# A change to a kernel

A Trainium2 kernel in Tile. Each change is traced through the code before it is run; then its result is given, and at the end why.

## The inputs

From the reference program:

~~~python
D_MODEL = 1024
BATCH = 1
SEQ = 512
DEPTH = 1
MEM_LEN = 256
HG_HEADS = 4
HG_KEY_DIM = 128
HG_VAL_DIM = 128
HG_CHUNK = 64
HG_QK = HG_HEADS * HG_KEY_DIM
HG_V = HG_HEADS * HG_VAL_DIM
SB_HEADS = 8
SB_HEAD_DIM = 64
SB_W = SB_HEADS * SB_HEAD_DIM
SB_BLOCK = 128
XA_HEADS = 4
XA_HEAD_DIM = D_MODEL // XA_HEADS
XA_W = XA_HEADS * XA_HEAD_DIM
N_GROUPS = 4
EXPERTS_PER_GROUP = 4
N_EXPERTS = N_GROUPS * EXPERTS_PER_GROUP
TOP_K_INNER = 2
EXPERT_FF = 512
IN_SPLITS = (HG_QK, HG_QK, HG_V, HG_V, SB_W, SB_W, SB_W, D_MODEL, D_MODEL)
N_IN = HG_QK * 2 + HG_V * 2 + SB_W * 3 + D_MODEL * 2
LN_EPS = 1e-5
RMS_EPS = 1e-6
DN_ALPHA = (2 * DEPTH) ** 0.25
DN_BETA = (8 * DEPTH) ** -0.25
kernel_name = "hybrid_hgrn2_stickbreaking_hmoe_deepnorm"
_drawn_inputs = setup_inputs
def setup_inputs(seed: int = 0) -> dict:
    key = jax.random.key(seed)
    ks = jax.random.split(key, 32)
    f32 = jnp.float32
    def nrm(k, shape, scale):
        return jax.random.normal(k, shape, f32) * scale
    def gain(k, shape):
        return jnp.ones(shape, f32) + 0.02 * jax.random.normal(k, shape, f32)
    return {
        "x": nrm(ks[0], (BATCH, SEQ, D_MODEL), 1.0),
        "mem": nrm(ks[1], (BATCH, MEM_LEN, D_MODEL), 1.0),
        "ln_in_g": gain(ks[2], (D_MODEL,)),
        "ln_in_b": nrm(ks[3], (D_MODEL,), 0.02),
        "w_in": nrm(ks[4], (DEPTH, D_MODEL, N_IN), D_MODEL ** -0.5),
        "hg_lb_logits": nrm(ks[5], (DEPTH + 1, HG_QK), 0.1),
        "hg_norm_g": gain(ks[6], (DEPTH, HG_VAL_DIM)),
        "w_branch_a": nrm(ks[7], (DEPTH, HG_V, D_MODEL), HG_V ** -0.5 * DN_BETA),
        "w_branch_b": nrm(ks[8], (DEPTH, SB_W, D_MODEL), SB_W ** -0.5 * DN_BETA),
        "w_mix_out": nrm(ks[9], (DEPTH, D_MODEL, D_MODEL), D_MODEL ** -0.5 * DN_BETA),
        "ln1_g": gain(ks[10], (DEPTH, D_MODEL)),
        "ln1_b": nrm(ks[11], (DEPTH, D_MODEL), 0.02),
        "xa_wq": nrm(ks[12], (DEPTH, D_MODEL, XA_W), D_MODEL ** -0.5),
        "xa_wk": nrm(ks[13], (DEPTH, D_MODEL, XA_W), D_MODEL ** -0.5),
        "xa_wv": nrm(ks[14], (DEPTH, D_MODEL, XA_W), D_MODEL ** -0.5 * DN_BETA),
        "xa_wo": nrm(ks[15], (DEPTH, XA_W, D_MODEL), XA_W ** -0.5 * DN_BETA),
        "ln2_g": gain(ks[16], (DEPTH, D_MODEL)),
        "ln2_b": nrm(ks[17], (DEPTH, D_MODEL), 0.02),
        "router_wg": nrm(ks[18], (DEPTH, D_MODEL, N_GROUPS), D_MODEL ** -0.5),
        "router_bg": nrm(ks[19], (DEPTH, N_GROUPS), 0.01),
        "router_we": nrm(ks[20], (DEPTH, D_MODEL, N_EXPERTS), D_MODEL ** -0.5),
        "router_be": nrm(ks[21], (DEPTH, N_EXPERTS), 0.01),
        "moe_w1": nrm(ks[22], (DEPTH, N_EXPERTS, D_MODEL, EXPERT_FF), D_MODEL ** -0.5),
        "moe_w3": nrm(ks[23], (DEPTH, N_EXPERTS, D_MODEL, EXPERT_FF), D_MODEL ** -0.5),
        "moe_w2": nrm(ks[24], (DEPTH, N_EXPERTS, EXPERT_FF, D_MODEL), EXPERT_FF ** -0.5 * DN_BETA),
        "ln3_g": gain(ks[25], (DEPTH, D_MODEL)),
        "ln3_b": nrm(ks[26], (DEPTH, D_MODEL), 0.02),
    }
def setup_inputs(seed=0):
    import zlib
    import numpy as np
    out = dict(_drawn_inputs(seed))
    spreads = {}
    factors = {'hg_lb_logits': 4.735,
     'hg_norm_g': 27.669,
     'router_bg': 22.019,
     'router_be': 34.094,
     'ln3_g': 21.811,
     'ln3_b': 21.869}
    for name, (base, spread) in spreads.items():
        noise = np.random.default_rng([zlib.crc32(name.encode()), seed]).standard_normal(out[name].shape)
        drawn = base * np.exp(spread * noise) if base else spread * noise
        out[name] = __import__('jax').numpy.asarray(drawn.astype(out[name].dtype))
    for name, factor in factors.items():
        out[name] = (out[name] * factor).astype(out[name].dtype)
    return out
~~~

## The kernel

This version passes the check below. Parts that the changes do not touch are left out, as marked.

~~~python
from contextlib import ExitStack
import concourse.bass as bass
import concourse.tile as tile
from concourse import mybir
from concourse._compat import with_exitstack
F32 = mybir.dt.float32
F32R = mybir.dt.float32r
BF = mybir.dt.bfloat16
I8 = mybir.dt.int8
I32 = mybir.dt.int32
AF = mybir.ActivationFunctionType
ALU = mybir.AluOpType
AX = mybir.AxisListType
P = 128
T = 512
NT = 4
# ... lines 17 to 56 stand in the diff
                router_wg, router_bg, router_we, router_be, moe_w1, moe_w3, moe_w2, ln3_g, ln3_b, out,
                dbg=None, stop=None):
    nc = tc.nc
    ctx.enter_context(tc.manual_schedule())
    pp = ctx.enter_context(tc.tile_pool(name="pp", bufs=1))
    ps = ctx.enter_context(tc.tile_pool(name="ps", bufs=4, space=bass.MemoryType.PSUM))
    def tap(name, ap):
        if dbg and name in dbg:
            nc.sync.dma_start(dbg[name], ap)
# ... lines 66 to 72 stand in the diff
    q_i, q_f, q_q, q_g, q_qs, q_ks, q_vs = (block(w_in, c, 8) for c in (1024, 512, 0, 1536, 2048, 2560, 3072))
    q_ga = [block(w_in, c, 8) for c in (3584, 4096)]
    q_ba = [block(w_branch_a, c, 4) for c in (0, 512)]
    q_gb = [block(w_in, c, 8) for c in (4608, 5120)]
    q_bb = [block(w_branch_b, c, 4) for c in (0, 512)]
    q_mix, q_k = ([block(w, c, 8) for c in (0, 512)] for w in (w_mix_out, xa_wk))
    q_v = [block(xa_wv, 0, 8)]
    q_xq = [block(xa_wq, c, 8) for c in (0, 512)]
    q_v.append(block(xa_wv, 512, 8))
    q_wo = [block(xa_wo, c, 8) for c in (0, 512)]
    q_w1, q_w3, q_w2 = {}, {}, {}
    for e in range(17):
        if e < 16:
            q_w1[e], q_w3[e] = block(moe_w1[0, e], 0, 8), block(moe_w3[0, e], 0, 8)
        if e > 0:
            q_w2[e - 1] = [W.add(moe_w2[0, e - 1, k * P:(k + 1) * P].rearrange("(k p) n -> p k n", p=P))
                           for k in range(4)]
    def acc():
        return ps.tile([P, 512], F32, tag="acc", name=nc.get_next_instruction_name() + "_acc")
    def msp():
        return ps.tile([P, 512], F32, tag="ms", name=nc.get_next_instruction_name() + "_ms")
    def slot(i, shape, dt=F32, name=None):
        return pp.tile(shape, dt, tag=f"slot{i}", name=name)
    def work(name, shape, dt=F32, bufs=2):
        return pp.tile(shape, dt, tag=name, bufs=bufs, name=nc.get_next_instruction_name() + name)
    xres = pp.tile([P, NT, D], F32, name="xres")
    nc.sync.dma_start(xres[:, 0], x[0:P])
    gb_row = slot(4, [1, 2, D], name="gb_row")
    nc.scalar.dma_start(gb_row[:, 0], ln_in_g.unsqueeze(0))
    nc.scalar.dma_start(gb_row[:, 1], ln_in_b.unsqueeze(0))
    nc.scalar.dma_start(xres[:, 1], x[P:2 * P])
    ones = pp.tile([1, P], F32, name="ones")
    nc.vector.memset(ones, 1.0)
    gb_in = pp.tile([P, 2, D], F32, tag="gb", name="gb_in")
    for i in range(4):
        a = ps.tile([P, 512], F32, tag="acc", name=f"gbacc{i}")
        nc.tensor.matmul(a, ones, gb_row.rearrange("p a d -> p (a d)")[:, i * 512:(i + 1) * 512], start=True, stop=True)
        nc.scalar.copy(gb_in[:, i // 2, (i % 2) * 512:(i % 2 + 1) * 512], a)
    def row_bcast(ap, n):
        return bass.AP(tensor=ap.tensor, offset=ap.offset, ap=[[0, P], [1, n]])
    def load_gb(g, b):
        t = pp.tile([P, 2, D], F32, tag="gb", name=nc.get_next_instruction_name() + "gb")
# ... lines 115 to 122 stand in the diff
    nc.gpsimd.memset(ident, 1.0)
    nc.gpsimd.affine_select(ident, ident, pattern=[[-1, P]], compare_op=ALU.is_equal, fill=0.0, base=0,
                            channel_multiplier=1)
    mhalf = pp.tile([P, 16], F32, name="mhalf")
    nc.gpsimd.memset(mhalf, -0.5)
    lbl = pp.tile([P, 2, 4], F32, name="lbl")
    for r in range(2):
        nc.gpsimd.dma_start(lbl[:, r], hg_lb_logits[r].rearrange("(h p) -> p h", p=P))
    normg = pp.tile([P, P], F32, name="normg")
    nc.gpsimd.dma_start(normg, row_bcast(hg_norm_g, P))
    masks = pp.tile([P, 7, 64], I8, name="masks")
    nc.gpsimd.memset(masks, 1)
    for lv in range(7):
# ... lines 136 to 138 left out
        nc.gpsimd.affine_select(mk, mk, pattern=[[-2 * m, nb], [0, m]], compare_op=ALU.is_ge, fill=0.0, base=0,
                                channel_multiplier=1)
        nc.gpsimd.affine_select(mk, mk, pattern=[[2 * m, nb], [0, m]], compare_op=ALU.is_gt, fill=0.0, base=m,
                                channel_multiplier=-1)
    def mm3(o, lh, ll, rh, rl, start, stop):
        nc.tensor.matmul(o, lh, rh, start=start, stop=False)
        nc.tensor.matmul(o, lh, rl, start=False, stop=False)
        nc.tensor.matmul(o, ll, rh, start=False, stop=stop)
    def split(hi, lo, src):
        nc.scalar.copy(hi, src)
        nc.vector.tensor_tensor(lo, src, hi.bitcast(F32), op=ALU.subtract)
    side = []
    def tick(n=1.0):
        for s in list(side):
            s[1] -= n
            while s[1] <= 0:
                try:
                    s[1] += next(s[0]) or 1
# ... lines 157 to 164 stand in the diff
    def rsqrt(o, v):
        nc.gpsimd.tensor_tensor(o, v, mhalf[:, :v.shape[-1]], op=ALU.pow)
    def layer_norm(xt, gb):
        st = work("bnst", [P, 2, 6])
        for i in range(2):
            nc.vector.bn_stats(st[:, i], xt[:, i * 512:(i + 1) * 512])
        mv = work("bnmv", [P, 4])
        nc.vector.bn_aggr(mv[:, 0:2], st.rearrange("p a b -> p (a b)"))
        nc.vector.tensor_scalar(mv[:, 2:3], mv[:, 1:2], 1e-5, None, op0=ALU.add)
        rsqrt(mv[:, 3:4], mv[:, 2:3])
        nc.vector.scalar_tensor_tensor(xt, xt, mv[:, 0:1], gb[:, 0], op0=ALU.subtract, op1=ALU.mult)
        nc.vector.scalar_tensor_tensor(xt, xt, mv[:, 3:4], gb[:, 1], op0=ALU.mult, op1=ALU.add)
    def transposed(xt, hi, lo, t, nk=8):
        for q in range(nk // 4):
            p = msp()
            for i in range(4):
# ... lines 181 to 212 stand in the diff
            wh, wl = W.get(j)
            for m, a in enumerate(accs):
                for kk in range(2):
                    k = 2 * qi + kk
                    mm3(a[:, :n], wh[:, kk, m * P:(m + 1) * P], wl[:, kk, m * P:(m + 1) * P], xh(k), xl(k), k == 0,
                        k == 2 * len(qs) - 1)
# ... lines 219 to 224 stand in the diff
        return lambda k, t: ts[k // 4][:, k % 4, t * P:(t + 1) * P]
    def rows(ts):
        return lambda k: ts[k // 4][:, k % 4]
    V = slot(4, [P, NT, 512], name="hgV")
    def start_tile(t):
        transposed(xres[:, t], hTh, hTl, t)
# ... lines 231 to 237 stand in the diff
    lbm = pp.tile([P, 4], F32, name="lbm")
    nc.vector.tensor_tensor(lbm, lbl[:, 0], lbl[:, 1], op=ALU.max)
    nc.vector.tensor_tensor(lbl, lbl, lbm[:, None, :].to_broadcast([P, 2, 4]), op=ALU.subtract)
    nc.scalar.activation(lbl, lbl, AF.Exp)
    nc.vector.tensor_tensor(lbm, lbl[:, 0], lbl[:, 1], op=ALU.add)
    nc.vector.reciprocal(lbm, lbm)
    nc.vector.tensor_tensor(lb[:, 0:4], lbl[:, 0], lbm, op=ALU.mult)
    nc.vector.tensor_scalar(lb[:, 4:8], lb[:, 0:4], -1.0, 1.0, op0=ALU.mult, op1=ALU.add)
    FF = slot(5, [P, 4, T], name="hgF")
    K = slot(7, [P, 4, T], name="hgK")
    Q = slot(8, [P, 4, T], name="hgQ")
    ST = slot(9, [P, 4, 4, P], name="hgST")
    def ev_f(h, a):
        sg = work("w2k", [P, T], bufs=7)
        nc.scalar.activation(sg, a, AF.Sigmoid)
        nc.vector.tensor_scalar(FF[:, h], sg, lb[:, 4 + h:5 + h], lb[:, h:h + 1], op0=ALU.mult, op1=ALU.add)
        nc.vector.tensor_scalar(K[:, h], FF[:, h], -1.0, 1.0, op0=ALU.mult, op1=ALU.add)
    trans(q_f, rows(hTh), rows(hTl), ev_f)
    trans(q_q, rows(hTh), rows(hTl), lambda h, a: nc.scalar.copy(Q[:, h], a))
    tap("F", FF)
# ... lines 258 to 370 left out
    def stick():
        items = [(pr, e, b) for pr in range(4) for e in range(2) for b in range(4)]
        AT, wts, o = {}, {}, {}
        def weights(pr, e, b):
            es = slice(64 * e, 64 * e + 64)
# ... lines 376 to 384 left out
            nc.gpsimd.affine_select(kp[:, d], kp[:, d], pattern=[[-1, P]], compare_op=ALU.is_gt, fill=1.0,
                                    base=0, channel_multiplier=1)
            nc.gpsimd.affine_select(be[:, d], be[:, d], pattern=[[-1, P]], compare_op=ALU.is_gt, fill=0.0,
                                    base=0, channel_multiplier=1)
# ... lines 389 to 402 left out
        def values(pr, e):
            h = 2 * pr + e
            es = slice(64 * e, 64 * e + 64)
# ... lines 406 to 424 left out
    for cb in range(2):
# ... lines 426 to 428 left out
    for cb in range(2):
# ... lines 430 to 433 left out
    mTh = [slot(i, [P, 4, T], F32R, name=f"mTh{i}") for i in (4, 11)]
    mTl = [slot(i, [P, 4, T], F32R, name=f"mTl{i}") for i in (7, 12)]
    memt = slot(0, [P, 2, D], name="memt")
    nc.gpsimd.dma_start(memt, mem.rearrange("(t p) d -> p t d", p=P))
    for cb in range(2):
        def ev_b(m, a):
            g = gt[cb][:, m]
            nc.vector.tensor_tensor(g, g, a, op=ALU.mult)
            nc.vector.tensor_tensor(g, g, Y[cb][:, m], op=ALU.add)
            split(mTh[cb][:, m], mTl[cb][:, m], g)
        trans(q_bb[cb], lambda k: oTb_h[:, k], lambda k: oTb_l[:, k], ev_b)
    tap("m", mTh[0].bitcast(F32))
    gb1 = load_gb(ln1_g, ln1_b)
    def residual(cb):
        def ev(t, a):
            s = xres[:, t, cb * 512:(cb + 1) * 512]
            nc.vector.scalar_tensor_tensor(s, s, ALPHA, a, op0=ALU.mult, op1=ALU.add)
        return ev
    meTh = slot(9, [P, 8, 256], F32R, name="meTh")
    meTl = slot(10, [P, 8, 256], F32R, name="meTl")
    def mem_side():
        yield 4
        for t in range(2):
            transposed(memt[:, t], [meTh[:, 0:4], meTh[:, 4:8]], [meTl[:, 0:4], meTl[:, 4:8]], t)
            yield 2
# ... lines 459 to 468 stand in the diff
    VXh = slot(13, [P, 2, D], F32R, name="VXh")
    VXl = slot(8, [P, 2, D], F32R, name="VXl")
    x1h = [slot(i, [P, 4, T], F32R, name=f"x1h{i}") for i in (0, 1)]
    x1l = [slot(i, [P, 4, T], F32R, name=f"x1l{i}") for i in (2, 3)]
    def x1_side():
        yield 8
        for t in range(NT):
            transposed(xres[:, t], x1h, x1l, t)
            yield 4
    begin(x1_side())
    for cb in range(2):
        trans(q_k[cb], lambda k: meTh[:, k], lambda k: meTl[:, k],
              lambda m, a: split(KXh[:, 4 * cb + m], KXl[:, 4 * cb + m], a), n=256)
    def project_v(cb):
        cs = slice(cb * 512, (cb + 1) * 512)
        natural(q_v[cb], lambda k, t: meTh[:, k, t * P:(t + 1) * P], lambda k, t: meTl[:, k, t * P:(t + 1) * P],
                lambda t, a: split(VXh[:, t, cs], VXl[:, t, cs], a), tiles=range(2))
    project_v(0)
    finish()
    gb2 = load_gb(ln2_g, ln2_b)
# ... lines 489 to 497 left out
    def scores(h):
        pt = [msp(), msp()]
        for tp in range(2):
# ... lines 501 to 506 left out
            mx = work("xamx", [P, 8], bufs=4)
# ... lines 508 to 510 left out
            for u in range(2):
                us = slice(u * 256, (u + 1) * 256)
                nc.scalar.activation(ex[:, us], s[:, us], AF.Exp, bias=mx[:, 2 + u:3 + u], scale=1.0 / 16,
                                     accum_out=mx[:, 4 + u:5 + u])
# ... lines 515 to 525 left out
        for mc in range(2):
            hi = work("w2k", [P, T], F32R, bufs=7)
            lo = work("w2k", [P, T], F32R, bufs=7)
            split(hi, lo, pt[mc])
            PT[h].append((hi, lo))
        yield 2
    def attend(h):
        oX[h] = slot((4, 7, 11, 12)[h], [P, 2, 2, T], F32R, name=f"oX{h}")
        for vc in range(2):
            o = msp()
            c0 = h * 256 + vc * P
            for mc in range(2):
                mm3(o, VXh[:, mc, c0:c0 + P], VXl[:, mc, c0:c0 + P], *PT[h][mc], mc == 0, mc == 1)
            split(oX[h][:, 0, vc], oX[h][:, 1, vc], o)
            yield 1
    def cross(heads):
        for h in heads:
            yield from scores(h)
            yield from attend(h)
    project_q(0)
    begin(cross((0, 1)))
    project_q(1)
    finish()
    def cross2():
# ... lines 550 to 565 stand in the diff
        n = 1
        for d in shape:
            n *= d
        w = n if dt != BF else n // 2
        t = m13[:, used[0]:used[0] + w]
        used[0] += w
        t = t if dt == F32 else t.bitcast(dt)
        names = "abc"[:len(shape)]
        if len(shape) == 1:
            return t
        return t.rearrange(f"p ({' '.join(names)}) -> p {' '.join(names)}", **{n: d for n, d in zip(names, shape)})
    wr = take([8, 20], F32)
    nc.gpsimd.dma_start(wr[:, :, 0:4], router_wg[0].rearrange("(k p) n -> p k n", p=P))
    nc.gpsimd.dma_start(wr[:, :, 4:20], router_we[0].rearrange("(k p) n -> p k n", p=P))
    rbias = take([20], F32)
    nc.gpsimd.dma_start(rbias[:, 0:4], row_bcast(router_bg, 4))
    nc.gpsimd.dma_start(rbias[:, 4:20], row_bcast(router_be, 16))
# ... lines 583 to 589 stand in the diff
    nc.gpsimd.memset(ones_b, 1.0)
    tri_b = take([P], BF)
    nc.gpsimd.memset(tri_b, 1.0)
    nc.gpsimd.affine_select(tri_b, tri_b, pattern=[[1, P]], compare_op=ALU.is_gt, fill=0.0, base=0,
                            channel_multiplier=-1)
    cols_b = take([NT, 16, 8], BF)
    nc.gpsimd.iota(cols_b[:, :, :, 0], pattern=[[0, NT], [0, 16]], base=0, channel_multiplier=1,
# ... lines 597 to 606 stand in the diff
    M12 = take([NT, 2, NE], F32)
    Mb = take([NT, NE], BF)
    pm = take([NT, NE], F32)
    rt = {}
    def route_in(t):
        nc.gpsimd.dma_start(x2d[t * P:(t + 1) * P], xres[:, t])
        for q in range(2):
            p = msp()
# ... lines 615 to 715 stand in the diff
    def turn_in(e):
        t = xgT[e % 2]
        for q in range(2):
            p = msp()
# ... lines 720 to 738 stand in the diff
        a = up(e, q_w1[e])
        sl = work("w2k", [P, T], bufs=7)
        nc.scalar.activation(sl, a, AF.Silu)
        b = up(e, q_w3[e])
        nc.vector.tensor_tensor(sl, sl, b, op=ALU.mult)
        return sl
    def turn_hidden(e, h):
        p = msp()
        for i in range(4):
            nc.tensor.transpose(p[:, i * P:(i + 1) * P], h[:, i * P:(i + 1) * P], ident)
        hT[e] = (work("w2k", [P, T], F32R, bufs=7), work("w2k", [P, T], F32R, bufs=7))
        split(*hT[e], p)
    def down(e):
        a = [acc(), acc()]
        hh, hl = hT.pop(e)
        for k, j in enumerate(q_w2[e]):
            wh, wl = W.get(j)
            for n in range(2):
# ... lines 757 to 769 stand in the diff
    blk = take([4, NE, 3])
    ev, bv, fl, cum = (blk[:, i] for i in range(4))
    nc.gpsimd.iota(ev, pattern=[[1, NE], [0, 3]], base=0, channel_multiplier=0, allow_small_or_imprecise_dtypes=True)
    nc.gpsimd.iota(bv, pattern=[[0, NE], [P, 3]], base=P, channel_multiplier=0, allow_small_or_imprecise_dtypes=True)
    nth = take([8])
    nc.gpsimd.iota(nth, pattern=[[1, 8]], base=1, channel_multiplier=0, allow_small_or_imprecise_dtypes=True)
    listed = take([2, 8])
    more = take([10], I32)
    def list_blocks():
        p = msp()
        for t in range(NT):
            nc.tensor.matmul(p[:, 0:NE], ones_b, Mb[:, t], start=t == 0, stop=t == NT - 1)
        cnt = work("rtL", [P, NE])
        nc.vector.tensor_copy(cnt, p[:, 0:NE])
        nc.vector.tensor_tensor(fl, cnt[:, :, None].to_broadcast([P, NE, 3]), bv, op=ALU.is_gt)
        f1, c1 = fl.rearrange("p a b -> p (a b)"), cum.rearrange("p a b -> p (a b)")
        nc.vector.tensor_tensor_scan(c1, f1, f1, 0.0, ALU.add, ALU.bypass)
        nc.vector.tensor_copy(more[:, 8:9], c1[:, 47:48])
        w = work("w2k", [P, 8, 48], bufs=7)
        hit = work("w2k", [P, 8, 48], bufs=7)
        nc.vector.tensor_tensor(hit, c1[:, None, :].to_broadcast([P, 8, 48]),
                                nth[:, :, None].to_broadcast([P, 8, 48]), op=ALU.is_equal)
        nc.vector.tensor_tensor(hit, hit, f1[:, None, :].to_broadcast([P, 8, 48]), op=ALU.mult)
        for i, v in enumerate((ev, bv)):
            nc.vector.tensor_tensor(w, hit, v.rearrange("p a b -> p (a b)")[:, None, :].to_broadcast([P, 8, 48]),
                                    op=ALU.mult)
            nc.vector.tensor_reduce(listed[:, i], w, op=ALU.add, axis=AX.X)
# ... lines 797 to 801 left out
    def one_block():
        nc.vector.tensor_copy(more[:, 0:1], listed[:, 0, 0:1])
        e = nc.sync.value_load(more[0:1, 0:1], min_val=0, max_val=NE - 1)
        eq = pp.tile([P, NE], F32, name="ob_eq", tag="rtL", bufs=2)
        nc.vector.tensor_scalar(eq, iota16, listed[:, 0, 0:1], None, op0=ALU.is_equal)
        s12 = slot(12, [P, 2, D], name="ob12")
        xo, xoT = s12[:, 0], s12[:, 1]
        t3 = work("w2k", [P, NT, 8, NE], bufs=7)
# ... lines 810 to 816 stand in the diff
                                eq[:, None, None, :].to_broadcast([P, NT, 8, NE]), op=ALU.mult)
        nc.vector.tensor_reduce(po[:, 16:48].rearrange("p (t c) -> p t c", c=8), t3, op=ALU.add, axis=AX.X)
        cb = work("oh2", [P, NT, 8], BF, bufs=1)
        nc.vector.tensor_copy(cb, po[:, 16:48].rearrange("p (t c) -> p t c", c=8))
        oh = work("sbk", [P, NT, P], BF)
# ... lines 822 to 831 stand in the diff
                                     bounds_check=T - 1, oob_is_err=False)
        for q in range(2):
            p = msp()
            for i in range(4):
                nc.tensor.transpose(p[:, i * P:(i + 1) * P], xo[:, (4 * q + i) * P:(4 * q + i + 1) * P], ident)
# ... lines 837 to 843 stand in the diff
            nc.sync.dma_start(w.rearrange("p (k n) -> p k n", n=src.shape[-1]), src)
            return w
        def dyn(w, r0, r1):
            return w[0, bass.ds(e, 1), r0:r1].rearrange("e (k p) n -> p (e k) n", p=P)
        hs = []
# ... lines 849 to 855 stand in the diff
                                     stop=k == 7)
            hs.append(a)
        h = work("w2k", [P, T], bufs=7)
        nc.scalar.activation(h, hs[0], AF.Silu)
        nc.vector.tensor_tensor(h, h, hs[1], op=ALU.mult)
        p = msp()
        for i in range(4):
            nc.tensor.transpose(p[:, i * P:(i + 1) * P], h[:, i * P:(i + 1) * P], ident)
        ht = work("w2k", [P, T], bufs=7)
# ... lines 865 to 877 stand in the diff
    for e in range(NE):
        if e == 2:
            list_blocks()
# ... lines 881 to 883 left out
        if e + 1 < NE:
# ... lines 885 to 888 left out
        if e + 2 < NE:
            gather(e + 2)
    down(NE - 1)
    gb3 = load_gb(ln3_g, ln3_b)
    for t in range(NT):
        y = slot((0, 1, 2, 3)[t], [P, 2, D], name=f"yt{t}")
        nc.sync.dma_start(y, yd.rearrange("(r n) d -> n r d", r=2)[t * P:(t + 1) * P])
        nc.vector.scalar_tensor_tensor(xres[:, t], xres[:, t], ALPHA, y[:, 0], op0=ALU.mult, op1=ALU.add)
        nc.vector.tensor_tensor(xres[:, t], xres[:, t], y[:, 1], op=ALU.add)
        layer_norm(xres[:, t], gb3)
        nc.scalar.dma_start(out[t * P:(t + 1) * P], xres[:, t])
# ... lines 900 to 903 left out
def kernel(**inputs):
# ... lines 905 to 911 left out
    for name in _INS:
        a = _np.ascontiguousarray(inputs[name])
        arrays[f"in_{name}_dram"] = a
        args.append(nc.dram_tensor(f"in_{name}_dram", a.shape, _mybir.dt.from_np(a.dtype), kind="ExternalInput").ap())
    for i, (shape, dtype) in enumerate(_OUTS):
        dt = _mybir.dt.from_np(_np.dtype(dtype))
        args.append(nc.dram_tensor(f"out_{i}_dram", shape, dt, kind="ExternalOutput").ap())
# ... lines 919 to 923 left out
~~~

## The check

Each version is built for the chip and then run in the instruction-level simulator with its race detector on. The run must end, and the outputs must be finite and agree with the reference within bounds. A version can fail by a data race, a semaphore race, a deadlock, NaN or inf, wrong values, a read of memory that it has not written, or a refusal by the build. The simulator fills memory that was never written with NaN and refuses most reads of bytes that still belong to an earlier tile. Tile gives a tile its slot at its first write; tiles of one tag take their slots in the order in which the code first writes them, while other ready work may be reordered; a deadlock over slots is found when the kernel is built.

## Change 1, to the kernel above

~~~diff
--- before.py
+++ after.py
@@ -17,40 +17,48 @@
 D = 1024
 ALPHA = 2.0 ** 0.25
 class Weights:
-    def __init__(self, nc, pool, ahead):
-        self.nc, self.pool, self.ahead = nc, pool, ahead
-        self.src, self.free, self.raw, self.parts = [], [], {}, {}
+    def __init__(self, nc, ahead):
+        self.nc, self.ahead = nc, ahead
+        self.src, self.raw_free, self.raw, self.parts = [], [], {}, {}
+        self.out_free, self.placed, self.own = [], {}, {}
         self.loaded = self.split = 0
     def add(self, ap):
         self.src.append(ap)
         return len(self.src) - 1
-    def buffers(self, bufs):
-        self.free += bufs
+    def buffers(self, raw=(), out=()):
+        self.raw_free += raw
+        self.out_free += out
         self.load()
     def load(self):
-        while self.free and self.loaded < len(self.src):
-            ap, buf = self.src[self.loaded], self.free.pop(0)
-            t = buf() if callable(buf) else buf
-            n = ap.shape[-1]
-            self.nc.sync.dma_start(t.rearrange("p (k n) -> p k n", n=n), ap)
-            self.raw[self.loaded] = (t, buf)
+        while self.raw_free and self.loaded < len(self.src):
+            ap, buf = self.src[self.loaded], self.raw_free.pop(0)
+            self.nc.sync.dma_start(buf.rearrange("p (k n) -> p k n", n=ap.shape[-1]), ap)
+            self.raw[self.loaded] = buf
             self.loaded += 1
     def prepare(self, upto):
         while self.split <= min(upto, len(self.src) - 1):
             j = self.split
-            raw, buf = self.raw.pop(j)
-            hi = self.pool.tile([P, 1024], F32R, tag="whi", bufs=4, name=f"whi{j}")
-            lo = self.pool.tile([P, 1024], F32R, tag="wlo", bufs=4, name=f"wlo{j}")
+            if j in self.placed:
+                hi, lo = self.placed[j]
+            elif self.out_free:
+                hi, lo = self.own[j] = self.out_free.pop(0)
+            else:
+                return
+            raw = self.raw.pop(j)
             self.nc.scalar.copy(hi, raw)
             self.nc.vector.tensor_tensor(lo, raw, hi.bitcast(F32), op=ALU.subtract)
             n = self.src[j].shape[-1]
             self.parts[j] = tuple(a.rearrange("p (k n) -> p k n", n=n) for a in (hi, lo))
             self.split += 1
-            self.free.append(buf)
+            self.raw_free.append(raw)
             self.load()
-    def get(self, j, last=None):
-        self.prepare(j + self.ahead if last is None else min(j + self.ahead, last))
+    def get(self, j):
+        self.prepare(j + self.ahead)
         return self.parts[j]
+    def done(self, j):
+        del self.parts[j]
+        if j in self.own:
+            self.out_free.append(self.own.pop(j))
 @with_exitstack
 def tile_kernel(ctx, tc, x, mem, ln_in_g, ln_in_b, w_in, hg_lb_logits, hg_norm_g, w_branch_a, w_branch_b,
                 w_mix_out, ln1_g, ln1_b, xa_wq, xa_wk, xa_wv, xa_wo, ln2_g, ln2_b,
@@ -66,7 +74,7 @@
     x, mem, out = x[0], mem[0], out[0]
     w_in, w_branch_a, w_branch_b, w_mix_out = w_in[0], w_branch_a[0], w_branch_b[0], w_mix_out[0]
     xa_wq, xa_wk, xa_wv, xa_wo = xa_wq[0], xa_wk[0], xa_wv[0], xa_wo[0]
-    W = Weights(nc, pp, 2)
+    W = Weights(nc, 2)
     def block(w, c0, nk):
         return [W.add(w[2 * q * P:(2 * q + 2) * P, c0:c0 + 512].rearrange("(k p) n -> p k n", p=P))
                 for q in range(nk // 2)]
@@ -115,8 +123,9 @@
         nc.gpsimd.dma_start(t[:, 0], row_bcast(g, D))
         nc.gpsimd.dma_start(t[:, 1], row_bcast(b, D))
         return t
-    W.buffers([(lambda i=i: pp.tile([P, 1024], F32, tag=f"raw{i}", name=nc.get_next_instruction_name() + "raw"))
-               for i in range(4)])
+    raws = pp.tile([P, 4, 1024], F32, name="raws")
+    outs = pp.tile([P, 4, 2, 1024], F32R, name="outs")
+    W.buffers([raws[:, i] for i in range(4)], [(outs[:, i, 0], outs[:, i, 1]) for i in range(4)])
     for t in (2, 3):
         nc.scalar.dma_start(xres[:, t], x[t * P:(t + 1) * P])
     ident = pp.tile([P, P], F32, name="ident")
@@ -157,8 +166,8 @@
                 except StopIteration:
                     side.remove(s)
                     break
-    def begin(gen):
-        side.append([gen, 0])
+    def begin(gen, wait=0):
+        side.append([gen, wait])
     def finish(gen=None):
         while side:
             tick()
@@ -181,32 +190,33 @@
                 nc.tensor.transpose(p[:, i * P:(i + 1) * P], xt[:, (4 * q + i) * P:(4 * q + i + 1) * P], ident)
             pv = p.rearrange("p (k n) -> p k n", n=P)
             split(hi[q][:, :, t * P:(t + 1) * P], lo[q][:, :, t * P:(t + 1) * P], pv)
-    def natural(qs, xh, xl, evac, tiles=range(NT), major=False, before=None):
-        if major:
-            for t in tiles:
-                if before:
-                    before(t)
-                a = acc()
-                for qi, j in enumerate(qs):
-                    wh, wl = W.get(j, None if t == tiles[-1] else qs[-1])
-                    for kk in range(2):
-                        k = 2 * qi + kk
-                        mm3(a, xh(k, t), xl(k, t), wh[:, kk], wl[:, kk], k == 0, k == 2 * len(qs) - 1)
-                    if j != qs[-1]:
-                        tick()
-                evac(t, a)
-                tick()
-            return
+    def piece(a, qi, qn, w, xh, xl, nk=2):
+        for kk in range(nk):
+            k = nk * qi + kk
+            mm3(a, xh(k), xl(k), w[0][:, kk], w[1][:, kk], k == 0, k == nk * qn - 1)
+    def natural(qs, xh, xl, evac, tiles=range(NT)):
         accs = [acc() for t in tiles]
         for qi, j in enumerate(qs):
-            wh, wl = W.get(j)
+            w = W.get(j)
             for t, a in zip(tiles, accs):
-                for kk in range(2):
-                    k = 2 * qi + kk
-                    mm3(a, xh(k, t), xl(k, t), wh[:, kk], wl[:, kk], k == 0, k == 2 * len(qs) - 1)
+                piece(a, qi, len(qs), w, lambda k: xh(k, t), lambda k: xl(k, t))
                 if j == qs[-1]:
                     evac(t, a)
                 tick()
+            W.done(j)
+    def natural_major(qss, xh, xl, evac, before=None):
+        for t in range(NT):
+            if before:
+                before(t)
+            for c, qs in enumerate(qss):
+                a = acc()
+                for qi, j in enumerate(qs):
+                    piece(a, qi, len(qs), W.get(j), lambda k: xh(k, t), lambda k: xl(k, t))
+                    if t == NT - 1:
+                        W.done(j)
+                    if j == qs[-1]:
+                        evac(c, t, a)
+                    tick()
     def trans(qs, xh, xl, evac, n=T):
         accs = [acc() for m in range(4)]
         for qi, j in enumerate(qs):
@@ -219,6 +229,7 @@
                 if j == qs[-1]:
                     evac(m, a[:, :n])
                 tick()
+            W.done(j)
     hTh = [slot(i, [P, 4, T], F32R, name=f"hTh{i}") for i in (0, 1)]
     hTl = [slot(i + 2, [P, 4, T], F32R, name=f"hTl{i}") for i in (0, 1)]
     def cols(ts):
@@ -231,7 +242,7 @@
         if t + 1 < NT:
             layer_norm(xres[:, t + 1], gb_in)
     layer_norm(xres[:, 0], gb_in)
-    natural(q_i, cols(hTh), cols(hTl), lambda t, a: nc.scalar.copy(V[:, t], a), major=True, before=start_tile)
+    natural_major([q_i], cols(hTh), cols(hTl), lambda c, t, a: nc.scalar.copy(V[:, t], a), before=start_tile)
     tap("h", xres)
     tap("V", V)
     lb = pp.tile([P, 8], F32, name="lb")
@@ -459,10 +470,10 @@
     begin(mem_side())
     natural(q_mix[0], cols(mTh), cols(mTl), residual(0))
     finish()
-    def ev_mix1(t, a):
+    def ev_mix1(c, t, a):
         residual(1)(t, a)
         layer_norm(xres[:, t], gb1)
-    natural(q_mix[1], cols(mTh), cols(mTl), ev_mix1, major=True)
+    natural_major([q_mix[1]], cols(mTh), cols(mTl), ev_mix1)
     tap("x1", xres)
     KXh = slot(5, [P, 8, 256], F32R, name="KXh")
     KXl = slot(6, [P, 8, 256], F32R, name="KXl")
@@ -550,16 +561,17 @@
         yield from scores(2)
         yield from scores(3)
     begin(cross2())
+    for i, j in enumerate(q_wo[0]):
+        w = slot(i, [P, 2, 1024], F32R, name=f"wo{i}")
+        W.placed[j] = (w[:, 0], w[:, 1])
     project_v(1)
     begin(attend(2))
     finish()
     begin(attend(3))
     finish()
     tap("oX", oX[0].bitcast(F32))
-    ring = [slot(i, [P, 2, D], name=f"ring{i}") for i in (0, 1, 2, 3, 5, 6, 9, 10)]
     def oc(part):
         return lambda k, t: oX[k // 2][:, part, k % 2, t * P:(t + 1) * P]
-    natural(q_wo[0], oc(0), oc(1), residual(0))
     m13 = slot(13, [P, 2 * D], name="m13")
     used = [0]
     def take(shape, dt=F32):
@@ -583,7 +595,7 @@
     w4 = take([4], F32)
     nc.gpsimd.iota(w4, pattern=[[-1, 4]], base=4, channel_multiplier=0, allow_small_or_imprecise_dtypes=True)
     off_row = take([1], F32)
-    nc.gpsimd.iota(off_row, pattern=[[0, 1]], base=4096, channel_multiplier=1, allow_small_or_imprecise_dtypes=True)
+    nc.gpsimd.iota(off_row, pattern=[[0, 1]], base=0, channel_multiplier=1, allow_small_or_imprecise_dtypes=True)
     slots_b = take([P], BF)
     nc.gpsimd.iota(slots_b, pattern=[[1, P]], base=0, channel_multiplier=0, allow_small_or_imprecise_dtypes=True)
     ones_b = take([P], BF)
@@ -597,10 +609,10 @@
                    allow_small_or_imprecise_dtypes=True)
     nc.gpsimd.iota(cols_b[:, :, :, 1], pattern=[[P, NT], [0, 16]], base=0, channel_multiplier=0,
                    allow_small_or_imprecise_dtypes=True)
-    nc.gpsimd.memset(cols_b[:, :, :, 2], 1.0)
+    nc.gpsimd.memset(cols_b[:, :, :, 2], -4096.0)
     nc.gpsimd.memset(cols_b[:, :, :, 7], 0.0)
-    W.buffers([s[:, i] for s in ring for i in range(2)])
-    x2T = slot(12, [P, 2, 8, P], name="x2T")
+    W.buffers([s[:, i] for s in [slot(i, [P, 2, D], name=f"ring{i}") for i in (5, 6, 9)] for i in range(2)])
+    x2T = slot(10, [P, 2, 8, P], name="x2T")
     x2d = tc.dram_tile([T, D], F32, name="x2d")
     yd = tc.dram_tile([2 * T, D], F32, name="yd")
     NE = 16
@@ -615,101 +627,134 @@
             for i in range(4):
                 nc.tensor.transpose(p[:, i * P:(i + 1) * P], xres[:, t, (4 * q + i) * P:(4 * q + i + 1) * P], ident)
             nc.scalar.copy(x2T[:, t % 2, 4 * q:4 * q + 4].rearrange("p k n -> p (k n)"), p)
+    rtp = {}
     def route_scores(t):
-        p = msp()
+        p = rtp[t] = msp()
         for k in range(8):
             nc.tensor.matmul(p[:, 0:20], x2T[:, t % 2, k], wr[:, k], start=k == 0, stop=k == 7)
-        rt[t] = L = work("rtL", [P, 20])
-        nc.vector.tensor_tensor(L, p[:, 0:20], rbias, op=ALU.add)
     def first_max(oh, v, mx, tmp, m2):
+        n = v.shape[1]
         nc.vector.tensor_reduce(mx, v, op=ALU.max, axis=AX.X)
-        nc.vector.scalar_tensor_tensor(tmp, v, mx, w4, op0=ALU.is_equal, op1=ALU.mult)
+        nc.vector.tensor_tensor(tmp, v, mx[:, :, None].to_broadcast([P, n, 4]), op=ALU.is_equal)
+        nc.vector.tensor_tensor(tmp, tmp, w4[:, None, :].to_broadcast([P, n, 4]), op=ALU.mult)
         nc.vector.tensor_reduce(m2, tmp, op=ALU.max, axis=AX.X)
-        nc.vector.tensor_scalar(oh, tmp, m2, None, op0=ALU.is_equal)
-    def softmax4(o, v, s):
-        nc.vector.tensor_reduce(s[:, 0:1], v, op=ALU.max, axis=AX.X)
-        nc.vector.tensor_scalar(s[:, 1:2], s[:, 0:1], -1.0, None, op0=ALU.mult)
-        nc.scalar.activation(o, v, AF.Exp, bias=s[:, 1:2], accum_out=s[:, 2:3])
-        nc.vector.reciprocal(s[:, 3:4], s[:, 2:3])
-        nc.vector.tensor_scalar(o, o, s[:, 3:4], None, op0=ALU.mult)
+        nc.vector.tensor_tensor(oh, tmp, m2[:, :, None].to_broadcast([P, n, 4]), op=ALU.is_equal)
     def route_choose(t):
-        L = rt[t]
-        s = work("rts", [P, 64])
-        pg, gh, es, pe, o1, o2, tmp = (s[:, 16 + 4 * i:20 + 4 * i] for i in range(7))
-        softmax4(pg, L[:, 0:4], s[:, 0:4])
-        first_max(gh, pg, s[:, 4:5], tmp, s[:, 5:6])
-        sel = work("rtsel", [P, 4, 4])
-        nc.vector.tensor_tensor(sel, L[:, 4:20].rearrange("p (j k) -> p k j", k=4),
-                                gh[:, None, :].to_broadcast([P, 4, 4]), op=ALU.mult)
-        nc.vector.tensor_reduce(es, sel, op=ALU.add, axis=AX.X)
-        softmax4(pe, es, s[:, 8:12])
-        first_max(o1, pe, s[:, 6:7], tmp, s[:, 5:6])
-        nc.vector.scalar_tensor_tensor(pe, o1, -2.0, pe, op0=ALU.mult, op1=ALU.add)
-        first_max(o2, pe, s[:, 7:8], tmp, s[:, 5:6])
-        for r, o in ((0, o1), (1, o2)):
-            nc.vector.tensor_tensor(M12[:, t, r].rearrange("p (j k) -> p j k", k=4),
-                                    gh[:, :, None].to_broadcast([P, 4, 4]), o[:, None, :].to_broadcast([P, 4, 4]),
-                                    op=ALU.mult)
+        s = rt[t] = work("rts", [P, 9, 20])
+        L, tmp, oh, oh2 = (s[:, i].rearrange("p (j k) -> p j k", k=4) for i in (0, 1, 2, 3))
+        mx, m2 = s[:, 4, 0:5], s[:, 4, 8:13]
+        nc.vector.tensor_tensor(s[:, 0], rtp[t][:, 0:20], rbias, op=ALU.add)
+        nc.vector.tensor_reduce(mx, L, op=ALU.max, axis=AX.X)
+        nc.vector.tensor_tensor(L, L, mx[:, :, None].to_broadcast([P, 5, 4]), op=ALU.subtract)
+        nc.scalar.activation(s[:, 0], s[:, 0], AF.Exp)
+        nc.vector.tensor_reduce(mx, L, op=ALU.add, axis=AX.X)
+        nc.vector.reciprocal(mx, mx)
+        nc.vector.tensor_tensor(L, L, mx[:, :, None].to_broadcast([P, 5, 4]), op=ALU.mult)
+        first_max(oh, L, s[:, 5, 0:5], tmp, m2)
+        nc.vector.scalar_tensor_tensor(s[:, 0], s[:, 2], -2.0, s[:, 0], op0=ALU.mult, op1=ALU.add)
+        first_max(oh2[:, 1:5], L[:, 1:5], s[:, 5, 6:10], tmp[:, 1:5], m2[:, 1:5])
+        gh = s[:, 2, 0:4, None].to_broadcast([P, 4, 4])
+        for r, o in ((0, oh), (1, oh2)):
+            nc.vector.tensor_tensor(M12[:, t, r].rearrange("p (j k) -> p j k", k=4), gh, o[:, 1:5], op=ALU.mult)
         nc.vector.tensor_tensor(Mb[:, t], M12[:, t, 0], M12[:, t, 1], op=ALU.add)
+    ohs = {}
+    def route_place(t):
         p = msp()
         for u in range(t):
             nc.tensor.matmul(p[:, 0:NE], ones_b, Mb[:, u], start=u == 0, stop=False)
         nc.tensor.matmul(p[:, 0:NE], tri_b, Mb[:, t], start=t == 0, stop=True)
         nc.vector.scalar_tensor_tensor(pm[:, t], p[:, 0:NE], 1.0, Mb[:, t], op0=ALU.add, op1=ALU.mult)
         nc.vector.tensor_scalar(pm[:, t], pm[:, t], -1.0, None, op0=ALU.add)
-        nc.vector.tensor_tensor(s[:, 12:13], s[:, 6:7], s[:, 7:8], op=ALU.add)
-        nc.vector.reciprocal(s[:, 13:14], s[:, 12:13])
-        nc.vector.tensor_scalar(s[:, 14:16], s[:, 6:8], s[:, 13:14], s[:, 4:5], op0=ALU.mult, op1=ALU.mult)
-        gm = work("rtg", [P, 2, NE])
-        nc.vector.tensor_scalar(gm[:, 0], M12[:, t, 0], s[:, 14:15], None, op0=ALU.mult)
-        nc.vector.scalar_tensor_tensor(gm[:, 0], M12[:, t, 1], s[:, 15:16], gm[:, 0], op0=ALU.mult, op1=ALU.add)
+        for e in range(2):
+            if t == 0:
+                ohs[e] = work("sbk", [P, NT, P], BF)
+            one_hot(e, t)
+    def one_hot(e, t):
+        nc.vector.tensor_scalar(ohs[e][:, t], slots_b, pm[:, t, e:e + 1], None, op0=ALU.is_equal)
+    def route_gates(t):
+        s = rt[t]
+        nc.vector.tensor_tensor(s[:, 6, 0:4], s[:, 5, 1:5], s[:, 5, 6:10], op=ALU.add)
+        nc.vector.reciprocal(s[:, 6, 0:4], s[:, 6, 0:4])
+        nc.vector.tensor_tensor(s[:, 6, 4:8], s[:, 5, 1:5], s[:, 6, 0:4], op=ALU.mult)
+        nc.vector.tensor_tensor(s[:, 6, 8:12], s[:, 5, 6:10], s[:, 6, 0:4], op=ALU.mult)
+        nc.vector.tensor_scalar(s[:, 6, 4:12], s[:, 6, 4:12], s[:, 5, 0:1], None, op0=ALU.mult)
+        g = [s[:, 7, 0:NE], s[:, 8, 0:NE]]
+        for r in range(2):
+            nc.vector.tensor_tensor(g[r].rearrange("p (j k) -> p j k", k=4),
+                                    M12[:, t, r].rearrange("p (j k) -> p j k", k=4),
+                                    s[:, 6, 4 + 4 * r:8 + 4 * r, None].to_broadcast([P, 4, 4]), op=ALU.mult)
+        nc.vector.tensor_tensor(g[0], g[0], g[1], op=ALU.add)
         nc.vector.tensor_copy(cols_b[:, t, :, 3], M12[:, t, 1])
         for i in range(3):
-            nc.vector.tensor_copy(cols_b[:, t, :, 4 + i], gm[:, i % 2])
+            nc.vector.tensor_copy(cols_b[:, t, :, 4 + i], g[i % 2])
             if i < 2:
-                nc.vector.tensor_tensor(gm[:, (i + 1) % 2], gm[:, i % 2], cols_b[:, t, :, 4 + i], op=ALU.subtract)
+                nc.vector.tensor_tensor(g[(i + 1) % 2], g[i % 2], cols_b[:, t, :, 4 + i], op=ALU.subtract)
     gidx = take([NE], I32)
     sidx = take([NE], I32)
     gate = take([NE], F32)
-    def slots_of(info, g, s, w):
-        n = info.shape[1]
-        f = work("slf", [P, 4, NE])
-        nc.vector.tensor_copy(f[:, 3, :n], info[:, :, 1])
-        nc.vector.tensor_tensor(f[:, 0, :n], f[:, 3, :n], info[:, :, 0], op=ALU.add)
-        nc.vector.tensor_scalar(f[:, 1, :n], info[:, :, 2], -1.0, 1.0, op0=ALU.mult, op1=ALU.add)
-        nc.vector.scalar_tensor_tensor(f[:, 0, :n], f[:, 1, :n], off_row, f[:, 0, :n], op0=ALU.mult, op1=ALU.add)
-        nc.vector.tensor_copy(g, f[:, 0, :n])
-        nc.vector.scalar_tensor_tensor(s, info[:, :, 3], float(T), f[:, 0, :n], op0=ALU.mult, op1=ALU.add)
-        nc.vector.tensor_copy(f[:, 2, :n], info[:, :, 4])
-        nc.vector.tensor_tensor(f[:, 2, :n], f[:, 2, :n], info[:, :, 5], op=ALU.add)
-        nc.vector.tensor_tensor(w, f[:, 2, :n], info[:, :, 6], op=ALU.add)
-    def dispatch(es):
+    slf = take([3, NE])
+    def rows_of(info, g, red):
+        nc.vector.tensor_reduce(red, info[:, :, 0:3], op=ALU.add, axis=AX.X)
+        nc.vector.tensor_scalar(g, red, 4096.0, None, op0=ALU.add)
+    def outs_of(info, s, w, red, f):
+        nc.vector.scalar_tensor_tensor(f, info[:, :, 3], float(T), red, op0=ALU.mult, op1=ALU.add)
+        nc.vector.tensor_scalar(red, red, 0.0, off_row, op0=ALU.is_equal, op1=ALU.mult)
+        nc.vector.scalar_tensor_tensor(s, f, 4096.0, red, op0=ALU.add, op1=ALU.add)
+        nc.vector.tensor_reduce(w, info[:, :, 4:7], op=ALU.add, axis=AX.X)
+    def sums(p, oh, col, c0, c1):
+        for t in range(NT):
+            nc.tensor.matmul(p[:, c0:c1], oh[:, t], col(t)[:, c0:c1], start=t == 0, stop=t == NT - 1)
+    def dispatch(e):
+        oh = ohs[e] = work("sbk", [P, NT, P], BF)
+        for t in range(NT):
+            one_hot(e, t)
         p = msp()
-        for i, e in enumerate(es):
-            oh = work("sbk", [P, NT, P], BF)
-            for t in range(NT):
-                nc.vector.tensor_scalar(oh[:, t], slots_b, pm[:, t, e:e + 1], None, op0=ALU.is_equal)
-            for t in range(NT):
-                nc.tensor.matmul(p[:, 8 * i:8 * i + 7], oh[:, t], cols_b[:, t, e, 0:7], start=t == 0, stop=t == NT - 1)
-        sl = slice(es[0], es[-1] + 1)
-        slots_of(p[:, 0:8 * len(es)].rearrange("p (e c) -> p e c", c=8), gidx[:, sl], sidx[:, sl], gate[:, sl])
-    def ev_wo1(t, a):
-        residual(1)(t, a)
-        layer_norm(xres[:, t], gb2)
-    natural(q_wo[1], oc(0), oc(1), ev_wo1, major=True)
-    tap("x2", xres)
-    for t in range(NT):
-        route_in(t)
-        route_scores(t)
-        route_choose(t)
+        sums(p, oh, lambda t: cols_b[:, t, e], 0, 7)
+        info, es = p[:, 0:8].unsqueeze(1), slice(e, e + 1)
+        rows_of(info, gidx[:, es], slf[:, 0, es])
+        outs_of(info, sidx[:, es], gate[:, es], slf[:, 0, es], slf[:, 1, es])
     xg = slot(8, [P, 2, D], name="xg")
     nc.gpsimd.memset(xg.rearrange("p a d -> p (a d)"), 0.0)
-    xgT = [slot(i, [P, 2, 8, P], F32R, name=f"xgT{i}") for i in (4, 7)]
-    ys = slot(11, [P, 2, D], name="ys")
     def gather(e):
         nc.gpsimd.indirect_dma_start(out=xg[:, e % 2], out_offset=None, in_=x2d[:, :],
                                      in_offset=bass.IndirectOffsetOnAxis(ap=gidx[:, e:e + 1], axis=0),
                                      bounds_check=T - 1, oob_is_err=False)
+    def route(t):
+        route_in(t)
+        yield 1
+        route_scores(t)
+        yield 1
+        route_choose(t)
+        yield 3
+        route_place(t)
+        route_gates(t)
+    def ev_wo(c, t, a):
+        residual(c)(t, a)
+        if c == 1:
+            layer_norm(xres[:, t], gb2)
+            if t < NT - 1:
+                begin(route(t), 6)
+    natural_major(q_wo, oc(0), oc(1), ev_wo)
+    tap("x2", xres)
+    finish()
+    W.buffers([s[:, i] for s in [slot(i, [P, 2, D], name=f"ring{i}") for i in (0, 1, 2, 3)] for i in range(2)])
+    t = NT - 1
+    route_in(t)
+    route_scores(t)
+    route_choose(t)
+    route_place(t)
+    early = [msp(), msp()]
+    for e in range(2):
+        sums(early[e], ohs[e], lambda t: cols_b[:, t, e], 0, 3)
+        rows_of(early[e][:, 0:8].unsqueeze(1), gidx[:, e:e + 1], slf[:, 0, e:e + 1])
+        gather(e)
+    route_gates(t)
+    for e in range(2):
+        sums(early[e], ohs[e], lambda t: cols_b[:, t, e], 3, 7)
+        es = slice(e, e + 1)
+        outs_of(early[e][:, 0:8].unsqueeze(1), sidx[:, es], gate[:, es], slf[:, 0, es], slf[:, 1, es])
+    xgT = [slot(i, [P, 2, 8, P], F32R, name=f"xgT{i}") for i in (4, 7)]
+    ys = slot(11, [P, 2, D], name="ys")
     def scatter(y, idx):
         nc.gpsimd.indirect_dma_start(out=yd[:, :], out_offset=bass.IndirectOffsetOnAxis(ap=idx, axis=0),
                                      in_=y, in_offset=None, bounds_check=2 * T - 1, oob_is_err=False)
@@ -720,19 +765,13 @@
             for i in range(4):
                 nc.tensor.transpose(p[:, i * P:(i + 1) * P], xg[:, e % 2, (4 * q + i) * P:(4 * q + i + 1) * P], ident)
             split(t[:, 0, 4 * q:4 * q + 4], t[:, 1, 4 * q:4 * q + 4], p.rearrange("p (k n) -> p k n", n=P))
-    dispatch([0])
-    gather(0)
-    dispatch([1])
-    gather(1)
     turn_in(0)
     hT = {}
     def up(e, qs):
         a = acc()
         for qi, j in enumerate(qs):
-            wh, wl = W.get(j)
-            for kk in range(2):
-                k = 2 * qi + kk
-                mm3(a, xgT[e % 2][:, 0, k], xgT[e % 2][:, 1, k], wh[:, kk], wl[:, kk], k == 0, k == 7)
+            piece(a, qi, 4, W.get(j), lambda k: xgT[e % 2][:, 0, k], lambda k: xgT[e % 2][:, 1, k])
+            W.done(j)
             tick()
         return a
     def hidden(e):
@@ -757,13 +796,14 @@
                 ns = slice(n * 512, (n + 1) * 512)
                 mm3(a[n], hh[:, k * P:(k + 1) * P], hl[:, k * P:(k + 1) * P], wh[:, 0, ns], wl[:, 0, ns], k == 0,
                     k == 3)
+            W.done(j)
             tick()
         for n in range(2):
             nc.scalar.activation(ys[:, e % 2, n * 512:(n + 1) * 512], a[n], AF.Copy, scale=gate[:, e:e + 1])
         scatter(ys[:, e % 2], sidx[:, e:e + 1])
     def dispatch_side():
         for e in range(2, NE):
-            dispatch([e])
+            dispatch(e)
             yield 2
     iota16 = take([NE])
     nc.gpsimd.iota(iota16, pattern=[[1, NE]], base=0, channel_multiplier=0, allow_small_or_imprecise_dtypes=True)
@@ -810,7 +850,7 @@
         nc.vector.tensor_tensor(t3[:, :, 0], pm, eq[:, None, :].to_broadcast([P, NT, NE]), op=ALU.mult)
         nc.vector.tensor_tensor(t3[:, :, 1], Mb, eq[:, None, :].to_broadcast([P, NT, NE]), op=ALU.mult)
         nc.vector.tensor_tensor(t3[:, :, 0], t3[:, :, 0], t3[:, :, 1], op=ALU.add)
-        po = work("rts", [P, 64])
+        po = work("ob64", [P, 64], bufs=1)
         nc.vector.tensor_reduce(po[:, 0:4], t3[:, :, 0], op=ALU.add, axis=AX.X)
         nc.vector.tensor_scalar(po[:, 0:4], po[:, 0:4], -1.0, listed[:, 1, 0:1], op0=ALU.add, op1=ALU.subtract)
         nc.vector.tensor_tensor(t3, cols_b.rearrange("p t e c -> p t c e"),
@@ -822,10 +862,11 @@
         for t in range(NT):
             nc.vector.tensor_scalar(oh[:, t], slots_b, po[:, t:t + 1], None, op0=ALU.is_equal)
         p = msp()
-        for t in range(NT):
-            nc.tensor.matmul(p[:, 0:7], oh[:, t], cb[:, t, 0:7], start=t == 0, stop=t == NT - 1)
+        sums(p, oh, lambda t: cb[:, t], 0, 7)
         ix = work("obx", [P, 2], I32, bufs=1)
-        slots_of(p[:, 0:8].rearrange("p (e c) -> p e c", c=8), ix[:, 0:1], ix[:, 1:2], po[:, 4:5])
+        info = p[:, 0:8].unsqueeze(1)
+        rows_of(info, ix[:, 0:1], po[:, 8:9])
+        outs_of(info, ix[:, 1:2], po[:, 4:5], po[:, 8:9], po[:, 9:10])
         nc.gpsimd.memset(xo, 0.0)
         nc.gpsimd.indirect_dma_start(out=xo, out_offset=None, in_=x2d[:, :],
                                      in_offset=bass.IndirectOffsetOnAxis(ap=ix[:, 0:1], axis=0),
@@ -837,7 +878,7 @@
             nc.scalar.copy(xoT[:, q * 512:(q + 1) * 512], p)
         g2 = pp.tile([P, 2, D], F32, tag="gb", name="obw")
         n = 0
-        def piece(src):
+        def fetch(src):
             nonlocal n
             w = g2[:, n % 2]
             n += 1
@@ -849,7 +890,7 @@
         for w in (moe_w1, moe_w3):
             a = acc()
             for q in range(4):
-                b = piece(dyn(w, 2 * q * P, (2 * q + 2) * P))
+                b = fetch(dyn(w, 2 * q * P, (2 * q + 2) * P))
                 for kk in range(2):
                     k = 2 * q + kk
                     nc.tensor.matmul(a, xoT[:, k * P:(k + 1) * P], b[:, kk * 512:(kk + 1) * 512], start=k == 0,
@@ -865,13 +906,13 @@
         nc.scalar.copy(ht, p)
         a = [acc(), acc()]
         for k in range(4):
-            b = piece(dyn(moe_w2, k * P, (k + 1) * P))
+            b = fetch(dyn(moe_w2, k * P, (k + 1) * P))
             for j in range(2):
                 nc.tensor.matmul(a[j], ht[:, k * P:(k + 1) * P], b[:, j * 512:(j + 1) * 512], start=k == 0, stop=k == 3)
         for j in range(2):
             nc.scalar.activation(xo[:, j * 512:(j + 1) * 512], a[j], AF.Copy, scale=po[:, 4:5])
         scatter(xo, ix[:, 1:2])
-        nx = work("rts", [P, 64])
+        nx = work("ob64", [P, 64], bufs=1)
         nc.vector.tensor_copy(nx[:, 0:14].rearrange("p (a b) -> p a b", a=2), listed[:, :, 1:8])
         nc.vector.tensor_copy(listed[:, :, 0:7], nx[:, 0:14].rearrange("p (a b) -> p a b", a=2))
     begin(dispatch_side())
~~~

### Trace

1. The hunks in order.
   - `Weights`: views of fixed tiles replace the tags `raw*`, `whi` and `wlo`; `placed`, `own` and `done` are new.
   - `raws` [P,4,1024] and `outs` [P,4,2,1024] are added; `begin` gains a wait.
   - `natural`, `natural_major`, `piece` and `trans` now call `W.done`.
   - q_wo[0] pieces go to slots 0 to 3. The ring is 5, 6, 9 first and 0 to 3 later. `x2T` moves from slot 12 to slot 10.
   - `off_row` base becomes 0 and `cols_b` column 2 becomes -4096.
   - Routing is rewritten on `s` [P,9,20] with `rtp`, `ohs` and `slf`.
   - `early` PSUM tiles are summed in two column ranges.
   - `one_block` uses tag `ob64`; its `piece` becomes `fetch`.

2. Space. `raws` is 16 KiB and `outs` 32 KiB, the same as four raw tags of 4 KiB plus 4+4 tiles of 4 KiB. `rts` grows from 256 to 720 bytes, twice, and `ob64` adds 256. `rtsel` (128), `rtg` (256) and the `slf` tag (512) go, and `rtL` shrinks. Net growth is about 250 bytes, and the full total cannot be formed because of left-out lines. m13 takes: 160+20+4+1+64+64+64+256+128+32+64+16+16+16+48+16+192+8+16+10 = 1195 of 2048 columns. It fits.

3. Can `get(j)` find its piece unsplit? There are four raw buffers and four output pairs. First trip: `get(0)` splits 0, 1, 2; `get(1)` splits 3; `get(2)` asks for 4, `out_free` is empty, and it returns before `raw.pop`. All four q_i pieces are held for tiles 0 to 2. At t=3 `W.done(0)`, `W.done(1)` return pairs; `get(2)` then splits 4 and `get(3)` splits 5. In `trans`, `get(4)` finds 4 present. In steady state j, j+1, j+2 need three pairs of four. Each split appends its raw buffer and calls `load()`, so `loaded` stays four ahead. This closes for all printed callers; callers in left-out lines are not visible.

4. q_wo holds eight pieces. Is `placed` filled before `prepare` arrives there? Add order is q_xq, then q_v[1] with four pieces, then q_wo. The last `get` of `project_q(1)` reaches only the second q_v[1] piece. The assignment stands before `project_v(1)`, whose third `get` first reaches q_wo[0]. The q_wo[1] pieces then need four `out_free` pairs; q_v[1] has returned its own through `W.done` by then. `get(wo1[2])` at t=0 wants a MoE piece, finds nothing free and returns. At t=3 `done` frees pairs again. Closed.

5. Slots 0 to 3: the earlier tiles x1h/x1l feed `project_q(1)`, finished in code order before the first `wo` write. Where the query parts live is in left-out lines. The later `ring0..3` is created after `natural_major(q_wo...)` and `finish()`, behind the last `wo` read. Slots 5, 6 (KX) are read last in `scores(3)`, and 9, 10 (meT) in `project_v(1)`. Both precede the new `ring5`, `ring6`, `ring9` and `x2T`. xgT in 4, 7 and `ys` in 11 are first written after the oX reads; oX3 keeps slot 12, and `x2T` no longer claims it.

6. Do route generators overlap and exhaust `ms` or `rts`? A tile of q_wo gives 8 ticks. `begin(route(t), 6)` comes before its tile's last tick, so route_in is at tick 6, scores 7, choose 8, place 11. The next generator begins before tick 9 and its route_in is at 14. No overlap, and the main loop uses only `acc`. `rtp[t]` is read one tick after it is written with no `msp` between. For t=2 `finish()` runs place and gates before tile 3's direct calls. `rts` with two buffers suffices.

7. Routing arithmetic. `L` views 5 groups of 4: row 0 the group logits, rows 1 to 4 the experts of each group. Old `L[:, 4:20]` as (j k) agrees. Softmax runs per row by max, Exp, sum and reciprocal. `oh` is s[:,2]; `s[:, 2] * -2 + s[:, 0]` removes the first maxima. `first_max` on rows 1:5 writes `oh2`, with mx in s[:,5,6:10]. mx (4,0:5) and m2 (4,8:13) are disjoint. M12 is gh[j] times o[1+j,k], as before. Gates: p1/(p1+p2) and p2/(p1+p2) times s[:,5,0:1], the group's probability, masked by M12. The bf16 three-part split alternates g[0], g[1], g[0] as before. Every field of `s` is written before it is read.

8. Index encoding. A filled slot sums p + 128t - 4096, so `red` + 4096 is the token, exact in bf16 terms and fp32 sum. An empty slot gives 4096, above the gather bound 511. In `outs_of`, filled: 512r + token - 4096 + 4096 + 0, since red is nonzero. Empty: 0 + 4096 + p, above 1023. The one_block path multiplies column 2 by `eq` and keeps -4096 exactly. The filled targets and the scatter targets agree with the old ones; outputs are I32 or F32.

9. The split `early` sums: the second group, columns 3:7, starts with start=True in the bank that holds columns 0:3. Does this lose the first sums? The Trainium skill's PSUM page says a first_mm matmul clears bits over the bank, not data, and this harms only a group still open. The first group has stopped at t=3, `rows_of` has put it into `slf`, and columns 0:3 are not read again. `outs_of` reads 3 and 4:7, all rewritten. Tile orders the DVE read against the later matmul on the same bank. Between the groups no other `msp` is written, so two of four banks are held.

10. Are cols_b columns ready for each group? Columns 0 to 2 come from iota and memset; 3 to 6 of tile 3 come from `route_gates(t)`, called before the second sums. Each `pm[:, t]` precedes its `one_hot(e, t)`: route_place(t) uses only Mb[u], u<=t. `ohs` 0 and 1 occupy both `sbk` buffers from route_place(0) until the second sums; `dispatch(2)` takes a buffer afterwards in code order. No cycle.

11. gather(0) and gather(1) read x2d after all four `route_in` writes, and xg after its memset; Tile tracks both tiles. `po` and `nx` share `ob64` with one buffer: the last `po` readers, the Copy with `scale=po[:, 4:5]`, stand before nx's first write. po fields 8 and 9 are free beside 0:5 and 16:48. Operands: GpSimd gets no PSUM; each DVE instruction has at most one PSUM tensor; mixed immediate and pointer scalars already occur. Nothing illegal shows.

12. Nothing in the printed lines fails. The riskiest new access is the second start=True sum into an `early` bank, closed by `rows_of` having copied columns 0:3 into `slf`. Next is the eight-piece hold of q_wo, closed by `placed` plus four returned pairs. What remains is left-out query placement and a tight but barely changed SBUF total. The forecast is a pass.

Verdict before the run: it passes the check (chance of passing: 87 in 100).

### Result

The version passed the check.

## Why change 1 passed

A near version deadlocked:

~~~text
DeadlockException: Deadlock detected!
Tile x2T_4547 (needed by I-4679, InstTensorCopy from kernel.py::629) is waiting for a slot of tag 'slot12' of pool 'pp' (bufs=1); all of that tag's slots are held by oX3_4499.
If the tiles on a line above must be live at the same time, raise bufs= for their tag or give some of them another tag.
  line 960, in kernel: with _tile.TileContext(nc) as tc:
~~~

From that version to this one:

~~~diff
--- before.py
+++ after.py
@@ -612,6 +612,6 @@
     nc.gpsimd.memset(cols_b[:, :, :, 2], -4096.0)
     nc.gpsimd.memset(cols_b[:, :, :, 7], 0.0)
-    W.buffers([s[:, i] for s in [slot(i, [P, 2, D], name=f"ring{i}") for i in (5, 6, 9, 10)] for i in range(2)])
-    x2T = slot(12, [P, 2, 8, P], name="x2T")
+    W.buffers([s[:, i] for s in [slot(i, [P, 2, D], name=f"ring{i}") for i in (5, 6, 9)] for i in range(2)])
+    x2T = slot(10, [P, 2, 8, P], name="x2T")
     x2d = tc.dram_tile([T, D], F32, name="x2d")
     yd = tc.dram_tile([2 * T, D], F32, name="yd")
~~~

The change interleaves routing with the output projection: `begin(route(t), 6)` starts from `ev_wo` for t 0 to 2, inside `natural_major(q_wo, oc(0), oc(1), ev_wo)`. Route 0 reaches `route_in(0)`, the first write of `x2T`, at its sixth tick, which is the fifth of tile 1's eight. Every tile, tile 3 included, still reads `oX[3]` in slot 12 as k 6 and 7 through `oX[k // 2]`.

The line that keeps this right is `x2T = slot(10, [P, 2, 8, P], name="x2T")`. Slot 10 held `meTl`, last read in `project_v(1)`, before `natural_major(q_wo, ...)` starts. Ring tile 10 is dropped from `for i in (5, 6, 9)`, so nothing else claims it.

The near version kept `x2T = slot(12, ...)` and put a ring tile in 10. Its message says so: `x2T_4547` waits on 'slot12', held by `oX3_4499`. The copy in `route_in` cannot start until `oX3` is released, and `oX3`'s last reads come later in the code. Likely the queue order under `manual_schedule` closes the cycle; the message names only the holder.

In the kernel before the change slot 12 was safe, because the `route_in` loop followed the whole of `natural(q_wo[1], ...)`. Deciding rule, from the check and the message: a slot is taken at first write.

On a chip. No chip run of this version is shown, and a pass in the simulator leaves that open.

The trace in hindsight. The forecast was right. Step 5 decides: `meTl` is last read in `project_v(1)`, and "oX3 keeps slot 12, and `x2T` no longer claims it". Step 6's ticks (6, 7, 8, 11, next route_in at 14) recount correctly; it did not join them to slot 12, so the danger of the old slot stayed unstated, and step 12 ranked the `early` bank above it. Step 2's 1195 columns and roughly 250 bytes (256) hold. A false statement, without effect on the forecast: step 1 lists `piece` among the callers of `W.done`, but `piece` only issues `mm3`; the printed calls stand in `natural`, `natural_major`, `trans`, `up` and `down`. Step 5 rested on left-out lines for the query tiles and the last KX reads; step 3 for unseen callers. The pass settles, for the simulator, the space total, the `early` second start and the query placement.

To carry over. When work is moved to run interleaved with a loop, check for each tile it first writes on a tag with `bufs=1` that the previous tile of that tag has its last read earlier in the code than that write, not in the loop's later trips.
